# A change to a kernel

A Trainium2 kernel in raw Bass. Each change is traced through the code before it is run; then its result is given, and at the end why.

## The inputs

From the reference program:

~~~python
D_MODEL = 1024
BATCH = 1
SEQ = 512
DEPTH = 2
DEC_BATCH = 8
DEC_SEQ = 1
PAST_LEN = 2048
PAGE_SIZE = 128
N_HEADS = 8
N_KV_HEADS = 2
KV_GROUP = N_HEADS // N_KV_HEADS
ATTN_WIDTH = D_MODEL // 2
HEAD_DIM = ATTN_WIDTH // N_HEADS
ROPE_THETA = 500000.0
N_IDX_HEADS = 8
IDX_DIM = 64
TOPK_MAX = 256
Q_BLOCK = 128
POOL_WINDOWS = (2, 4, 8, 16)
N_POOL_GROUPS = len(POOL_WINDOWS)
POOL_WIDTH = D_MODEL - ATTN_WIDTH
POOL_GROUP_DIM = POOL_WIDTH // N_POOL_GROUPS
POOL_BUF = max(POOL_WINDOWS) - 1
D_FF = 2816
CONV_WIDTH = 3
RMS_EPS = 1e-6
SPLIT_SIZES = (ATTN_WIDTH, N_KV_HEADS * HEAD_DIM, N_KV_HEADS * HEAD_DIM,
               N_IDX_HEADS * IDX_DIM, IDX_DIM, N_IDX_HEADS, POOL_WIDTH)
IN_WIDTH = sum(SPLIT_SIZES)
kernel_name = "hymba_dsa_pool_convffn_step"
_drawn_inputs = setup_inputs
def setup_inputs(seed: int = 0) -> dict:
    key = jax.random.key(seed)
    ks = jax.random.split(key, 24)
    n_pages = PAST_LEN // PAGE_SIZE
    n_phys = (DEC_BATCH * n_pages * 5) // 4
    f32 = jnp.float32
    nrm = lambda k, shape, s=1.0: jax.random.normal(k, shape, f32) * s
    gain = lambda k: 1.0 + 0.05 * jax.random.normal(k, (DEPTH, D_MODEL), f32)
    page_table = jax.random.permutation(ks[7], n_phys)[:DEC_BATCH * n_pages].reshape(DEC_BATCH, n_pages).astype(jnp.int32)
    return {
        'x_prompt': nrm(ks[0], (BATCH, SEQ, D_MODEL)),
        'x_sample': nrm(ks[1], (DEC_BATCH, DEC_SEQ, D_MODEL)),
        'cache_k': nrm(ks[2], (DEPTH, n_phys, PAGE_SIZE, N_KV_HEADS, HEAD_DIM)),
        'cache_v': nrm(ks[3], (DEPTH, n_phys, PAGE_SIZE, N_KV_HEADS, HEAD_DIM)),
        'cache_idx_k': nrm(ks[4], (DEPTH, n_phys, PAGE_SIZE, IDX_DIM)),
        'state_pool': nrm(ks[5], (DEPTH, DEC_BATCH, POOL_BUF, POOL_WIDTH)),
        'state_conv': nrm(ks[6], (DEPTH, DEC_BATCH, CONV_WIDTH - 1, D_FF)),
        'page_table': page_table,
        'g_pre_mix': gain(ks[8]),
        'w_in': nrm(ks[9], (DEPTH, D_MODEL, IN_WIDTH), D_MODEL ** -0.5),
        'w_pool': nrm(ks[10], (DEPTH, N_POOL_GROUPS, POOL_GROUP_DIM, POOL_GROUP_DIM), POOL_GROUP_DIM ** -0.5),
        'pool_scale': 1.0 + 0.1 * nrm(ks[11], (DEPTH, POOL_WIDTH)),
        'w_out': nrm(ks[12], (DEPTH, D_MODEL, D_MODEL), D_MODEL ** -0.5),
        'g_post_mix': gain(ks[13]),
        'g_pre_ffn': gain(ks[14]),
        'w_gate': nrm(ks[15], (DEPTH, D_MODEL, D_FF), D_MODEL ** -0.5),
        'w_val': nrm(ks[16], (DEPTH, D_MODEL, D_FF), D_MODEL ** -0.5),
        'conv_w': nrm(ks[17], (DEPTH, CONV_WIDTH, D_FF), 0.5),
        'conv_b': nrm(ks[18], (DEPTH, D_FF), 0.02),
        'w_down': nrm(ks[19], (DEPTH, D_FF, D_MODEL), D_FF ** -0.5),
        'g_post_ffn': gain(ks[20]),
    }
def setup_inputs(seed=0):
    import zlib
    import numpy as np
    out = dict(_drawn_inputs(seed))
    spreads = {}
    factors = {'conv_b': 2.801}
    for name, (base, spread) in spreads.items():
        noise = np.random.default_rng([zlib.crc32(name.encode()), seed]).standard_normal(out[name].shape)
        drawn = base * np.exp(spread * noise) if base else spread * noise
        out[name] = __import__('jax').numpy.asarray(drawn.astype(out[name].dtype))
    for name, factor in factors.items():
        out[name] = (out[name] * factor).astype(out[name].dtype)
    return out
~~~

## The kernel

This version passes the check below. Parts that the changes do not touch are left out, as marked.

~~~python
from contextlib import ExitStack
import numpy as np
import concourse.bass as bass
# ... lines 4 to 9 stand in the diff
AX = mybir.AxisListType
P = 128
D_MODEL, SEQ, DEPTH, NB = 1024, 512, 2, 8
PAST, PAGE = 2048, 128
N_PHYS = 160
N_HEADS, HD = 8, 64
TOPK_P, TOPK_S = 128, 256
WINDOWS = (2, 4, 8, 16)
POOL_BUF = 15
D_FF = 2816
# ... lines 20 to 22 left out
KD = D_MODEL // P
NF = D_FF // P
TOK = SEQ + NB
HT = TOK // 2
NT = SEQ // P
NPG = PAST // PAGE
NPP = NPG // 2
KVW = 328
NEG = -3.0e38
TAKEN = -3.3e38
KEYS_BEFORE = {1: 0, 2: 256, 3: 640}
KEYS_ALL = 1152
# ... lines 35 to 43 left out
def constants():
    c = np.zeros((P, NCONST), np.float32)
    def put(name, a, rows=P):
        lo, hi = CO[name]
# ... lines 48 to 91 left out
    lo, hi = CO["bits"]
# ... lines 93 to 96 left out
QI_T, XP_T, Q_T, PM_T, WO_T, GV_T = 0, 4, 8, 12, 16, 24
DN_T = GV_T + 2 * NF
TILES = DN_T + KD
EVAC_DN = GV_T
EVACS = EVAC_DN + KD
C_WO, C_GV = 8, 12
C_DN = C_GV + NF
# ... lines 104 to 113 stand in the diff
        def __init__(self, name, per):
            self.sem, self.per = ctx.enter_context(nc.semaphore(name)), per
        def __call__(self, rnd, n):
            return self.sem, rnd * self.per + n
    class Steps(Signal):
# ... lines 119 to 123 left out
        def last(self):
            return self(self.rnd, self.n)
# ... lines 126 to 133 stand in the diff
            return C[0:rows, lo:hi]
        ident, ones = const("ident"), const("ones")
        xT = sb("xT", [P, KD, TOK])
        hT = sb("hT", [P, KD, TOK])
        moR = sb("moR", [P, KD * TOK])
        mo = moR[:, :].rearrange("p (k t) -> p k t", k=KD)
        yR = sb("yR", [P, NF * TOK])
        yT = yR[:, :].rearrange("p (k t) -> p k t", k=NF)
        W = sb("W", [P, 2, NF * P])
# ... lines 143 to 147 left out
        NAT = sb("NAT", [P, 5, KVW])
        kid = sb("kid", [P, 5, 2, HD])
        kT = sb("kT", [P, TOK])
        kiT = sb("kiT", [P, TOK])
        WI = sb("WI", [P, 5, 8])
        QQ = sb("QQ", [P, 8 * TOK])
# ... lines 154 to 160 stand in the diff
        ix = SQ0[0:16, 0:256].rearrange("p (w b i) -> p w b i", w=2, b=NB)
        ixf = SQ0[0:16, 256:384].rearrange("p (b i) -> p b i", b=NB)
# ... lines 163 to 169 stand in the diff
        gpm = sb("gpm", [P, KD])
        SUM = TS
        SEL = sb("SEL", [P, 3 * KEYS_ALL])
        SCT, WK, NOT = (SEL[:, i * KEYS_ALL:(i + 1) * KEYS_ALL] for i in range(3))
        M8 = sb("M8", [P, 2, 8])
        XPb = sb("XPb", [P, 4, POOL_BUF + SEQ])
        XS = sb("XS", [P, 4, NB])
        G = SEL[:, 0:2 * 522].rearrange("p (a t) -> p a t", a=2)
# ... lines 178 to 183 stand in the diff
        IK = yR[:, 0:64 * P].rearrange("p (j d) -> p j d", j=64)
        KG = yR[:, 0:16 * P].rearrange("p (j d) -> p j d", j=16)
        VG = yR[:, 2048:4096].rearrange("p (j d) -> p j d", j=16)
        KTS = yR[:, 4096:6144].rearrange("p (j d) -> p j d", j=16)
# ... lines 188 to 218 left out
        ps = ctx.enter_context(nc.psum_tensor("ps", [P, 8, 512], F32))
        def main(g):
            return ps[:, 2 * (g % 2):2 * (g % 2) + 2, 0:HT]
        def halves(ap):
            return ap.rearrange("p (f t) -> p f t", f=2)
        const_in = Signal("const_in", 0)
# ... lines 225 to 230 stand in the diff
        prep_ev = Signal("prep_ev", 4)
        x_ready = Signal("x_ready", 16)
        sq_ready = Signal("sq_ready", 16)
        sq_used = Signal("sq_used", 4 * (KD - 1))
        col_mm = Signal("col_mm", 4)
        col_var = Signal("col_var", 8)
        col_root = Signal("col_root", 4)
# ... lines 238 to 244 stand in the diff
        kid_ready = Signal("kid_ready", 1)
        kt_mm = Signal("kt_mm", 3)
        kt_ev = Signal("kt_ev", 4)
        tile_done = Signal("tile_done", TILES)
        evac = Signal("evac", EVACS)
        val_used = Signal("val_used", NF)
# ... lines 251 to 307 left out
        gate_ev = Signal("gate_ev", NF)
        conv_done = Signal("conv_done", NF)
        gelu_done = Signal("gelu_done", NF)
# ... lines 311 to 317 stand in the diff
        dve_step = Steps("dve_step", 231)
        passed = {e.engine: Signal(f"passed{i}", 0) for i, e in
                  enumerate((nc.sync, nc.gpsimd, nc.tensor, nc.scalar, nc.vector))}
        ffn_step = Steps("ffn_step", 5)
        pool_step = Signal("pool_step", 1)
        def gain(a, k):
            return V[:, 8 * a + k:8 * a + k + 1]
        G_PRE_MIX, G_POST_MIX, G_PRE_FFN, G_POST_FFN = range(4)
        def wslot(c):
            return W[:, c % 2, :]
# ... lines 328 to 331 left out
        def wait_alone(eng, sem, value):
            eng.wait_ge(sem, value)
            eng.sem_inc(passed[eng.engine].sem, 1)
# ... lines 335 to 337 left out
        def _(sp):
            sp.dma_start(C[:, :], A["consts"]).then_inc(const_in.sem, 16)
            sp.dma_start(PT[:, :, :].rearrange("p b j -> p (b j)"),
                         A["page_table"].rearrange("b j -> (b j)").partition_broadcast(P)).then_inc(const_in.sem, 16)
            sp.dma_start(x_rows, A["x_prompt"][0].rearrange("(t p) d -> p t d", p=P)).then_inc(x_in.sem, 16)
            sp.dma_start(xs_rows, A["x_sample"][:, 0, :]).then_inc(x_in.sem, 16)
            def layer(l):
                w_in = A["w_in"][l].rearrange("(k p) n -> p k n", p=P)
                def load(c):
                    s = w_in_slot[c % 2].sem
# ... lines 348 to 355 left out
                    elif c < 7:
                        for u in range(2):
                            for n in range(2):
                                c0 = Q0 + 256 * n + HD * (2 * (c - 5) + u)
                                d = P * u + HD * n
                                sp.dma_start(pair_w(c)[:, :, d:d + HD], w_in[:, :, c0:c0 + HD]).then_inc(s, 16)
# ... lines 362 to 383 left out
                sp.dma_start(v[102:124, :], A["conv_b"][l].rearrange("(k p) -> k p", p=P)).then_inc(vec_in.sem, 16)
                sp.dma_start(state_rows[0:NB * POOL_BUF, :], A["state_pool"][l].rearrange("b r c -> (b r) c")
                             ).then_inc(vec_in.sem, 16)
                sp.dma_start(conv_rows, A["state_conv"][l].rearrange("b j f -> (b j) f")).then_inc(vec_in.sem, 16)
                wait_alone(sp, *tile_done(l, 0))
# ... lines 389 to 392 left out
                for c in (3, 4):
                    wait_alone(sp, *tile_done(l, 2 * (c - 2)))
                    load(c)
                wait_alone(sp, *nat_ready(l, 1))
                for t, name in ((0, "prompt"), (4, "sample")):
# ... lines 398 to 405 left out
                    at = (lambda a, b: src[:, :, a:b]) if t == 0 else (lambda a, b: src[:, a:b])
                    sp.dma_start(kvd[0], at(0, 128)).then_inc(out_sync.sem, 16)
                    sp.dma_start(kvd[1], at(200, 328)).then_inc(out_sync.sem, 16)
                    sp.dma_start(kid_d, at(128, 192)).then_inc(out_sync.sem, 16)
                for c in (5, 6, 7):
                    wait_alone(sp, *tile_done(l, 2 * (c - 2)))
                    load(c)
                wait_alone(sp, *tile_done(l, PM_T))
                load(8)
                sp.dma_start(O["new_pool_sample"][l, :, 0:14, :], A["state_pool"][l, :, 1:15, :]
                             ).then_inc(out_sync.sem, 16)
                sp.dma_start(O["new_conv_sample"][l, :, 0, :], A["state_conv"][l, :, 1, :]
                             ).then_inc(out_sync.sem, 16)
                wait_alone(sp, *pout_ev(l, 1))
                sp.dma_start(O["new_pool_prompt"][l, 0], POUT[0:15, :]).then_inc(out_sync.sem, 16)
                sp.dma_start(O["new_pool_sample"][l, :, 14, :], POUT2[:, :]).then_inc(out_sync.sem, 16)
                wait_alone(sp, *tile_done(l, WO_T))
                load(9)
# ... lines 424 to 451 stand in the diff
                wait_alone(sp, *y_ev(0, 2 * t + 2))
                sp.dma_start(O["y_prompt"][0, t * P:(t + 1) * P, :], x_rows[:, t, :]).then_inc(y_out.sem, 16)
# ... lines 454 to 460 stand in the diff
            k_rows = A["cache_k"].rearrange("l n r h d -> (l n r) (h d)")
            v_rows = A["cache_v"].rearrange("l n r h d -> (l n r) (h d)")
            gp.wait_ge(tables.sem, 3)
            gp.wait_ge(x_turned.sem, KD)
            def cos_part(l, j):
                wait_alone(gp, *evac(l, Q_T - 4 + j + 1))
# ... lines 467 to 469 left out
            def add_updates(l, at):
                for k in range(KD):
                    wait_alone(gp, *upd(l, at + k + 1))
                    nc.gpsimd.tensor_tensor(xT[:, k, :], xT[:, k, :], mo[:, k, :], ALU.add
                                            ).then_inc(x_ready.sem, 1)
            def layer(l):
                wait_alone(gp, *tile_done(l, 0))
# ... lines 477 to 484 left out
                for j in range(4):
                    wait_alone(gp, *evac(l, XP_T + j + 1))
# ... lines 487 to 527 left out
        def _(pe):
            mm, turn = nc.tensor.matmul, nc.tensor.transpose
# ... lines 530 to 539 left out
            def token_sums(l, n):
                pe.wait_ge(*sq_used(l, (KD - 1) * (n + 1)))
# ... lines 542 to 545 left out
            def along_tokens(l, n):
                pe.wait_ge(*col_ready(l, n + 1))
                for t in range(5):
                    a, b = t * P, min(t * P + P, TOK)
                    for f in range(2):
                        lo, hi = max(a, f * HT), min(b, (f + 1) * HT)
                        if lo < hi:
                            last = mm(ps[:, 4 + f, lo - f * HT:hi - f * HT], rcol[0:b - a, t:t + 1].broadcast_to([b - a, P]),
                                      ident[0:b - a, lo - a:hi - a], start=True, stop=True)
                last.then_inc(row_mm.sem, 1)
            def arrived(l, c):
                pe.wait_ge(*w_in_slot[c % 2](l, 16 * dmas_before(c)))
            def product(g, lhsT, rhs, nk, extras=None, before=None):
                for k in range(nk):
                    if before:
                        before(k)
                    for f in range(2):
                        last = mm(ps[:, 2 * (g % 2) + f, 0:HT], lhsT(k), rhs[:, k, f * HT:(f + 1) * HT],
                                  start=(k == 0), stop=(k == nk - 1))
                    if extras and k % 2 == 1 and k < nk - 1:
                        extras.pop(0)()
# ... lines 567 to 572 stand in the diff
                turn(ps[:, 7, 0:124], vec_rows[0:124, :], ident[0:124, 0:124])
                rows = NB * POOL_BUF
# ... lines 575 to 582 left out
                for t in range(5):
                    m, bank = (P, t) if t < NT else (NB, 6)
                    pe.wait_ge(*(evac(l, 0) if t < NT else prep_ev(l, 4)))
                    for k in range(KD):
                        if t == 0:
                            pe.wait_ge(*h_ready(l, k + 1))
# ... lines 589 to 597 left out
                def partner(j):
                    pe.wait_ge(*evac(l, (QI_T if j < 4 else Q_T - 4) + j + 1))
# ... lines 600 to 610 left out
                for j in range(4):
                    if j % 2 == 0:
                        arrived(l, 1 + j // 2)
                    pe.wait_ge(*(kv_ev(l, 2 + 2 * j) if j < 2 else evac(l, j - 1)))
# ... lines 615 to 811 left out
                pe.wait_ge(*o_ev(l, NT))
                pe.wait_ge(*so_ev(l, 2))
                pe.wait_ge(*qk_used(l, UNITS))
                for m in range(KD):
                    if m % 2 == 0:
                        arrived(l, C_WO + m // 2)
                    if m >= 2:
                        pe.wait_ge(*evac(l, WO_T + m - 1))
# ... lines 820 to 860 stand in the diff
                layer(l)
            for n in range(10):
                t, half = divmod(n, 2)
                m = P if t < NT else NB
                if n == 0:
                    pe.wait_ge(*x_ready(DEPTH, KD))
# ... lines 867 to 872 left out
        def _(act):
            def copy(out, in_):
                return nc.scalar.activation(out, in_, ACT.Copy)
            for k in range(KD):
# ... lines 877 to 879 left out
                copy(xT[:, k, SEQ:TOK], ps[:, b + 1, 0:NB]).then_inc(x_ready.sem, 1)
            def roots(l, n):
                act.wait_ge(*col_var(l, 2 * n + 2))
                nc.scalar.activation(rcol[:, :], rcol[:, :], ACT.Sqrt).then_inc(col_root.sem, 1)
# ... lines 884 to 908 stand in the diff
                roots(l, 0)
                act.wait_ge(*col_ready(l, 1))
                act.wait_ge(*out_sync(l, 0))
# ... lines 912 to 918 left out
                def q_copy(j, g):
                    act.wait_ge(*tile_done(l, g + 1))
# ... lines 921 to 923 left out
                    copy(halves(QZ[:, j % 2, :]), main(g)).then_inc(evac.sem, 1)
# ... lines 925 to 931 left out
                copy(kiT[:, 0:SEQ], ps[:, 4, :]).then_inc(kt_ev.sem, 1)
                act.wait_ge(*kt_mm(l, 2))
                copy(kT[:, 0:SEQ], ps[:, 5, :]).then_inc(kt_ev.sem, 1)
                act.wait_ge(*kt_mm(l, 3))
                copy(kiT[:, SEQ:TOK], ps[:, 7, 0:NB]).then_inc(kt_ev.sem, 1)
                copy(kT[:, SEQ:TOK], ps[:, 7, 8:8 + NB]).then_inc(kt_ev.sem, 1)
# ... lines 938 to 948 left out
                lo, hi = slice(0, 64), slice(64, 128)
# ... lines 950 to 952 left out
                copy(low[:, 0], qiT[lo, :, SEQ:TOK]).then_inc(qib_ev.sem, 1)
# ... lines 954 to 983 left out
                copy(qb[lo, :, 0:4].rearrange("p b j -> p j b"), qT[lo, :, SEQ:TOK]).then_inc(qib_ev.sem, 1)
                copy(qb[hi, :, 4:8].rearrange("p b j -> p j b"), qT[hi, :, SEQ:TOK]).then_inc(qib_ev.sem, 1)
# ... lines 986 to 993 left out
                def probs_copied(i):
# ... lines 995 to 998 left out
                    copy(ART[:, i % 2, 0:n], ps[:, 4 + i % 2, 0:n]).then_inc(pt_ev.sem, 1)
# ... lines 1000 to 1013 left out
                for q in range(4):
                    act.wait_ge(*ks_mm(l, q + 1))
                    copy(KTS[:, 4 * q:4 * q + 4, :].rearrange("p j d -> p (j d)"), ps[:, 3, :]).then_inc(ks_ev.sem, 1)
                act.wait_ge(*qs_mm(l, 1))
                copy(sc2[:, :], ps[:, 3, 0:P]).then_inc(qs_ev.sem, 1)
                act.wait_ge(*qs_mm(l, 3))
                copy(SA[:, 0:256], ps[0:64, 3, P:3 * P]).then_inc(qs_ev.sem, 1)
# ... lines 1021 to 1024 left out
                copy(pT2[:, :, :].rearrange("p t c -> p (t c)"), ps[:, 3, 0:P]).then_inc(sp_ev.sem, 1)
                copy(pn[:, :], ps[0:8, 3, P:P + 64]).then_inc(sp_ev.sem, 1)
                act.wait_ge(*so_mm(l, 1))
                for n in range(2):
# ... lines 1029 to 1038 stand in the diff
                    act.wait_ge(*conv_done(l, i + 1))
                    if not first:
                        act.wait_ge(*val_used(l, i - 1))
                    nc.scalar.activation(GE[:, u, :], CV[:, u, :], ACT.Gelu_apprx_tanh).then_inc(gelu_done.sem, 1)
                    act.wait_ge(*co_mm(l, i + 1))
# ... lines 1044 to 1056 stand in the diff
            for n in range(10):
                t, half = divmod(n, 2)
                act.wait_ge(y_mm.sem, n + 1)
                dst = x_rows[:, t, :] if t < NT else xs_rows
                m = P if t < NT else NB
                copy(dst[0:m, 512 * half:512 * half + 512], ps[0:m, n % 4, :]).then_inc(y_ev.sem, 1)
        @block.vector
# ... lines 1064 to 1070 stand in the diff
            nc.vector.memset(rcol[:, :], 1.0)
            dve.wait_ge(const_in.sem, 32)
            for g in range(2):
                r = slice(64 * g, 64 * g + 64)
                ts(idxI[r, :, :], PT[r, :, g:NPG:2], 64.0, const("row64")[r], ALU.mult, ALU.add
# ... lines 1076 to 1087 stand in the diff
                    ts(rcol[0:r, c], ps[0:r, 4, 300:305][:, c], 1.0 / D_MODEL, EPS, ALU.mult, ALU.add
# ... lines 1089 to 1096 stand in the diff
                    stt(halves(mo[:, k, :]), halves(mo[:, k, :]), gain(a, k), ps[:, 4:6, 0:HT], ALU.mult, ALU.mult
                        ).then_inc(upd.sem, 1)
            def layer(l):
                st = dve_step
                st.begin(l)
# ... lines 1102 to 1107 stand in the diff
                st.add(tt(cosR, const("cosT"), rstd[:, :], ALU.mult))
                st.add(tt(sinR, const("sinT"), rstd[:, :], ALU.mult))
# ... lines 1110 to 1118 left out
                then_wait(tt(r4[3], x1, s, ALU.mult))
                tt(x1, r4[0], r4[1], ALU.subtract)
                tt(x2, r4[2], r4[3], ALU.add).then_inc(nat_ready.sem, 1)
                ts(WI[:, :, :], NAT[:, :, 192:200], 8 ** -0.5, None, ALU.mult).then_inc(nat_ready.sem, 1)
# ... lines 1123 to 1125 left out
                def rope(j):
# ... lines 1127 to 1129 left out
                    if j < 4:
                        dve.wait_ge(*evac(l, QI_T + j + 1))
                        tt(QC[:, j % 2, :], QZ[:, j % 2, :], cosR, ALU.mult).then_inc(qc_ready.sem, 1)
                    dve.wait_ge(*rot_mm(l, j + 1))
                    tt(halves(TS[:, :]), ps[:, 6:8, 0:HT], halves(sinR), ALU.mult).then_inc(rot_used.sem, 1)
                    dve.wait_ge(*rot_used(l, j + 1))
                    dve.wait_ge(*qc_ready(l, j + 1))
                    tt(dst, TS[:, :], QC[:, j % 2, :], ALU.add).then_inc(rope_done.sem, 1)
# ... lines 1138 to 1150 left out
                def best(t, r):
                    lo, n = KEYS_BEFORE[t], P * (t + 1)
# ... lines 1153 to 1155 left out
                def taken(t, r):
                    lo, n = KEYS_BEFORE[t], P * (t + 1)
# ... lines 1158 to 1160 left out
                def chosen(t):
                    lo, n = KEYS_BEFORE[t], P * (t + 1)
# ... lines 1163 to 1286 left out
                def pick_e():
                    dve.wait_ge(*list_ev(l, 1))
                    then_wait(stt(ixf[:, :, :], ix[:, 0], float(PAGE), ix[:, 1], ALU.mult, ALU.add))
# ... lines 1290 to 1322 left out
                then_wait(tt(tmp8[:, :], ps[0:64, 3, 400:408], const("diag", 64), ALU.mult))
# ... lines 1324 to 1326 left out
                then_wait(stt(SA[:, 255:256], snegc, NEG, SA[:, 255:256], ALU.mult, ALU.add))
                nc.vector.tensor_reduce(sm[:, 0:1], SA[:, :], AX.X, ALU.max, negate=True).then_inc(ss_ready.sem, 1)
                dve.wait_ge(*se_ready(l, 1))
                then_wait(nc.vector.reciprocal(sm[:, 2:3], sm[:, 1:2]))
                ts(PA[:, :], PA[:, :], sm[:, 2:3], None, ALU.mult).then_inc(sp_ready.sem, 1)
# ... lines 1332 to 1345 stand in the diff
                        (lambda at: V[:, bass.ds(i + at, 1)])
                    w0, w1, w2, bias = (col(a) for a in (36, 36 + NF, 36 + 2 * NF, 102))
# ... lines 1348 to 1353 stand in the diff
                    else:
                        dve.wait_ge(*conv_done(l, i - 1))
                        dve.wait_ge(*co_mm(l, i - 1))
                    tt(halves(G[:, u, 2:522]), main(0), halves(rstd[:, :]), ALU.mult).then_inc(gate_ev.sem, 1)
                    dve.wait_ge(*gate_ev(l, i + 1))
                    if not first:
                        dve.wait_ge(*gelu_done(l, i - 1))
                    fs.add(ts(cv[:, 0:SEQ], g[:, 0:SEQ], w0, bias, ALU.mult, ALU.add))
                    fs.add(ts(cv[:, SEQ:TOK], cs[:, :, 0], w0, bias, ALU.mult, ALU.add))
                    dve.wait_ge(*fs.last())
                    fs.add(stt(cv[:, 0:SEQ], g[:, 1:SEQ + 1], w1, cv[:, 0:SEQ], ALU.mult, ALU.add))
# ... lines 1365 to 1370 stand in the diff
                    fs.end()
                    dve.wait_ge(*tile_done(l, i * 2 + (GV_T + 2)))
# ... lines 1373 to 1384 stand in the diff
    "y_prompt": (1, SEQ, D_MODEL), "y_sample": (NB, 1, D_MODEL),
    "new_k_prompt": (DEPTH, 1, SEQ, 2, HD), "new_v_prompt": (DEPTH, 1, SEQ, 2, HD),
    "new_ik_prompt": (DEPTH, 1, SEQ, HD), "new_pool_prompt": (DEPTH, 1, POOL_BUF, 512),
# ... lines 1388 to 1392 left out
def kernel(**inputs):
# ... lines 1394 to 1398 left out
    A = {n[3:]: nc.dram_tensor(n, a.shape, mybir.dt.from_np(a.dtype), kind="ExternalInput").ap()
         for n, a in arrays.items()}
    O = {n: nc.dram_tensor(f"out_{n}", s, F32, kind="ExternalOutput").ap() for n, s in _SHAPES.items()}
# ... lines 1402 to 1405 left out
~~~

## The check

Each version is built for the chip and then run in the instruction-level simulator with its race detector on. The run must end, and the outputs must be finite and agree with the reference within bounds. A version can fail by a data race, a semaphore race, a deadlock, NaN or inf, wrong values, a read of memory that it has not written, or a refusal by the build. The simulator fills memory that was never written with NaN and refuses most reads of bytes that still belong to an earlier tile.

## Change 1, to the kernel above

~~~diff
--- before.py
+++ after.py
@@ -4,6 +4,7 @@
 from concourse import mybir
 F32 = mybir.dt.float32
 BF16 = mybir.dt.bfloat16
+F32R = mybir.dt.float32r
 I32 = mybir.dt.int32
 ALU = mybir.AluOpType
 ACT = mybir.ActivationFunctionType
@@ -104,10 +105,11 @@
 CHUNKS = C_DN + KD
 CHUNK_DMAS = {0: 3, 1: 1, 2: 1, 3: 1, 4: 1, 5: 4, 6: 4, 7: 1, 8: 3, 9: 3, 10: 3, 11: 3}
 def dmas_before(c):
-    return sum(CHUNK_DMAS.get(i, 2 if i < C_DN else 1) for i in range(c % 2, c + 1, 2))
+    return sum(CHUNK_DMAS.get(i, 1) for i in range(c % 2, c + 1, 2))
 SLOT_DMAS = (dmas_before(CHUNKS - 2), dmas_before(CHUNKS - 1))
 UNITS = NT * N_HEADS
 BITS = 31
+SPLITS = 2 * NF + 2 * KD
 def build(nc, A, O, scratch):
     ctx = ExitStack()
     class Signal:
@@ -126,8 +128,12 @@
         def end(self):
             assert self.n == self.per, (self.sem, self.n)
     with ctx:
+        place = {}
         def sb(name, shape, dt=F32):
+            place[name] = -(-nc.sbuf_base // 32) * 32
             return ctx.enter_context(nc.sbuf_tensor(name, shape, dt))
+        def rounded(name, shape):
+            return nc.alloc_sbuf_tensor_at(name + "_r", shape, F32R, offset=place[name])
         C = sb("C", [P, NCONST])
         def const(name, rows=P):
             lo, hi = CO[name]
@@ -154,7 +160,8 @@
         qiT = QQ[:, 0:4 * TOK].rearrange("p (k t) -> p k t", k=4)
         qT = QQ[:, 4 * TOK:].rearrange("p (k t) -> p k t", k=4)
         conv_rows = QQ[0:16, 0:D_FF]
-        QZ = sb("QZ", [P, 2, TOK])
+        QZC = sb("QZC", [P, 4 * TOK])
+        QZ, QC = (QZC[:, a:a + 2 * TOK].rearrange("p (a t) -> p a t", a=2) for a in (0, 2 * TOK))
         SQ = sb("SQ", [P, 4, TOK])
         RB = SQ[:, :, 0:SEQ]
         SQ0 = SQ[:, 0, :]
@@ -163,7 +170,6 @@
         ixi = SQ0[0:16, 384:512].bitcast(I32).rearrange("p (b i) -> p b i", b=NB)
         sc2 = SQ[:, 1, 0:P]
         pT2 = SQ[:, 1, P:2 * P].rearrange("p (t c) -> p t c", t=2)
-        QC = sb("QC", [P, 2, TOK])
         TS = sb("TS", [P, TOK])
         rstd = sb("rstd", [P, TOK])
         rcol = sb("rcol", [P, 5])
@@ -178,6 +184,20 @@
         CV = SEL[:, 1044:1044 + 2 * TOK].rearrange("p (a t) -> p a t", a=2)
         GE = SEL[:, 2084:2084 + 2 * TOK].rearrange("p (a t) -> p a t", a=2)
         CVO = QQ[32:42, 0:D_FF]
+        flat = {n: rounded(n, [P, size]) for n, size in
+                (("W", 2 * NF * P), ("hT", KD * TOK), ("moR", KD * TOK), ("yR", NF * TOK), ("QZC", 4 * TOK),
+                 ("SQ", 4 * TOK), ("XPb", 4 * (POOL_BUF + SEQ)), ("QQ", 8 * TOK), ("SEL", 3 * KEYS_ALL),
+                 ("NAT", 5 * KVW), ("kid", 10 * HD), ("kT", TOK), ("kiT", TOK))}
+        def tile_of(name, a):
+            return flat[name][:, a * TOK:(a + 1) * TOK]
+        def lower_w(slot, a, b):
+            return flat["W"][:, slot * NF * P + a:slot * NF * P + b]
+        WH = [flat["QZC"], flat["SQ"]]
+        DH = [[[(0, flat["QZC"][:, 0:16 * P], 16)], [(16, flat["QQ"][:, D_FF:D_FF + 6 * P], 6)]],
+              [[(0, flat["XPb"][:, 0:16 * P], 16)],
+               [(16, flat["QQ"][:, D_FF + 6 * P:D_FF + 10 * P], 4), (20, flat["SEL"][:, 6 * TOK:6 * TOK + 2 * P], 2)]]]
+        YH = [tile_of(n, a) for n, tiles in (("NAT", range(3)), ("kid", range(1)), ("kT", range(1)), ("kiT", range(1)),
+                                             ("SEL", range(6)), ("hT", range(8)), ("SQ", range(2, 4))) for a in tiles]
         POUT, POUT2 = QZ[0:15, 0, 0:512], QZ[0:NB, 1, 0:512]
         S, S2, J, J2, SA, PA = (yR[0:64, 6144 + 257 * i:6401 + 257 * i] for i in range(6))
         posI = yR[:, 7686:8070].bitcast(I32).rearrange("p (a c) -> p a c", a=3)
@@ -225,6 +245,7 @@
         x_in = Signal("x_in", 0)
         x_turned = Signal("x_turned", 0)
         w_in_slot = [Signal("w_in_slot0", 16 * SLOT_DMAS[0]), Signal("w_in_slot1", 16 * SLOT_DMAS[1])]
+        w_val_slot = [Signal(f"w_val_slot{u}", 16 * NF // 2) for u in range(2)]
         vec_in = Signal("vec_in", 16 * 9)
         pages_in = Signal("pages_in", 16 * 64)
         prep_mm = Signal("prep_mm", 1)
@@ -238,7 +259,13 @@
         col_ready = Signal("col_ready", 4)
         row_mm = Signal("row_mm", 4)
         rstd_ready = Signal("rstd_ready", 2)
-        h_ready = Signal("h_ready", 16)
+        h_ready = Signal("h_ready", KD)
+        hhi_ready = Signal("hhi_ready", KD)
+        hlo_ready = Signal("hlo_ready", KD)
+        whi_ready = Signal("whi_ready", SPLITS)
+        wlo_ready = Signal("wlo_ready", SPLITS)
+        yhi_ready = Signal("yhi_ready", NF)
+        ylo_ready = Signal("ylo_ready", NF)
         kv_mm = Signal("kv_mm", 5)
         kv_ev = Signal("kv_ev", 5)
         nat_ready = Signal("nat_ready", 2)
@@ -311,7 +338,8 @@
         y_ready = val_used
         co_mm = Signal("co_mm", NF)
         co_ev = Signal("co_ev", NF)
-        out_sync = Signal("out_sync", 16 * 12)
+        out_conv = Signal("out_conv", 16 * 2)
+        out_sync = Signal("out_sync", 16 * 10)
         y_mm = Signal("y_mm", 0)
         y_ev = Signal("y_ev", 0)
         y_out = Signal("y_out", 0)
@@ -424,28 +452,33 @@
                 for c in (10, 11):
                     wait_alone(sp, *tile_done(l, WO_T + 2 * (c - 9)))
                     load(c)
-                def gate_value(i, slot):
-                    d = W[:, slot, 0:2048].rearrange("p (a k n) -> p a k n", a=2, k=KD)
-                    for a, name in enumerate(("w_gate", "w_val")):
-                        sp.dma_start(d[:, a], A[name][l].rearrange("(k p) (i n) -> p k i n", p=P, n=P)[:, :, i, :]
-                                     ).then_inc(w_in_slot[slot].sem, 16)
-                wait_alone(sp, *tile_done(l, WO_T + 6))
-                gate_value(0, 0)
-                wait_alone(sp, *tile_done(l, WO_T + 8))
-                gate_value(1, 1)
-                with sp.Fori(1, NF // 2) as i:
+                def gate_or_value(i, slot, a):
+                    d = W[:, slot, 1024 * a:1024 * (a + 1)].rearrange("p (k n) -> p k n", k=KD)
+                    w = A[("w_gate", "w_val")[a]][l].rearrange("(k p) (i n) -> p k i n", p=P, n=P)
+                    sp.dma_start(d, w[:, :, i, :]).then_inc((w_in_slot, w_val_slot)[a][slot].sem, 16)
+                def down(m, slot):
+                    sp.dma_start(wslot(slot)[:, :].rearrange("p (k n) -> p k n", k=NF),
+                                 A["w_down"][l].rearrange("(k p) (m n) -> p k m n", p=P, n=P)[:, :, m, :]
+                                 ).then_inc(w_in_slot[slot].sem, 16)
+                for i in range(2):
+                    wait_alone(sp, *tile_done(l, WO_T + 6 + 2 * i))
+                    for a in range(2):
+                        gate_or_value(i, i, a)
+                with sp.Fori(1, NF // 2) as r:
                     for u in range(2):
-                        wait_alone(sp, tile_done.sem, l * TILES + i * 4 + (GV_T - 4 + 2 * u + 2))
-                        gate_value(i * 2 + u, u)
-                with sp.Fori(0, KD // 2) as m:
+                        for a in range(2):
+                            wait_alone(sp, tile_done.sem, l * TILES + r * 4 + (GV_T - 4 + 2 * u + a + 1))
+                            gate_or_value(r * 2 + u, u, a)
+                for m in range(2):
+                    wait_alone(sp, *tile_done(l, DN_T - 2 + 2 * m))
+                    down(m, m)
+                with sp.Fori(1, KD // 2) as m:
                     for u in range(2):
                         wait_alone(sp, tile_done.sem, l * TILES + m * 2 + (DN_T - 1 + u))
-                        sp.dma_start(wslot(u)[:, :].rearrange("p (k n) -> p k n", k=NF),
-                                     A["w_down"][l].rearrange("(k p) (m n) -> p k m n", p=P, n=P)[:, :, m * 2 + u, :]
-                                     ).then_inc(w_in_slot[u].sem, 16)
+                        down(m * 2 + u, u)
                 wait_alone(sp, *co_ev(l, NF))
-                sp.dma_start(O["new_conv_prompt"][l, 0], CVO[0:2, :]).then_inc(out_sync.sem, 16)
-                sp.dma_start(O["new_conv_sample"][l, :, 1, :], CVO[2:10, :]).then_inc(out_sync.sem, 16)
+                sp.dma_start(O["new_conv_prompt"][l, 0], CVO[0:2, :]).then_inc(out_conv.sem, 16)
+                sp.dma_start(O["new_conv_sample"][l, :, 1, :], CVO[2:10, :]).then_inc(out_conv.sem, 16)
             with sp.Fori(0, DEPTH) as l:
                 layer(l)
             for t in range(NT):
@@ -454,7 +487,8 @@
             wait_alone(sp, *y_ev(0, 10))
             sp.dma_start(O["y_sample"][:, 0, :], xs_rows).then_inc(y_out.sem, 16)
             sp.wait_ge(y_out.sem, 16 * 5)
-            sp.wait_ge(out_sync.sem, 16 * 12 * DEPTH)
+            sp.wait_ge(out_sync.sem, 16 * 10 * DEPTH)
+            sp.wait_ge(out_conv.sem, 16 * 2 * DEPTH)
         @block.gpsimd
         def _(gp):
             page_pairs = A["cache_idx_k"].rearrange("l n (r e) d -> (l n r) (e d)", e=2)
@@ -567,6 +601,15 @@
                 last.then_inc(tile_done.sem, 1)
                 if extras:
                     extras.pop(0)()
+            def product_in_parts(g, hi, lo, xhi, xlo, nk, before=None):
+                for k in range(nk):
+                    if before:
+                        before(k)
+                    for n, (w, x) in enumerate(((hi, xhi), (hi, xlo), (lo, xhi))):
+                        for f in range(2):
+                            last = mm(ps[:, 2 * (g % 2) + f, 0:HT], w(k), x(k)[:, f * HT:(f + 1) * HT],
+                                      start=(k == 0 and n == 0), stop=(k == nk - 1 and n == 2))
+                last.then_inc(tile_done.sem, 1)
             def layer(l):
                 pe.wait_ge(*vec_in(l, 16 * 9))
                 pe.wait_ge(*co_ev(l, 0))
@@ -820,41 +863,49 @@
                     tile8(WO_T + m, C_WO + m // 2, m % 2)
                 token_sums(l, 1)
                 along_tokens(l, 1)
-                def gate_value(i, r, u, first):
-                    slot = w_in_slot[u]
-                    pe.wait_ge(slot.sem, l * slot.per + r * 32 + 16 * (dmas_before(C_GV - 2 + u) + 2))
-                    w = W[:, u, 0:2048].rearrange("p (a k n) -> p a k n", a=2, k=KD)
-                    def h_there(k):
-                        pe.wait_ge(*h_ready(l, KD + k + 1))
-                    if first and u == 0:
+                def gate_value(i, u, first):
+                    def parts(g, before=None):
+                        pe.wait_ge(*wlo_ready(l, i * 2 + (g + 1)))
+                        product_in_parts(g, lambda k: WH[u][:, 1024 * g + P * k:1024 * g + P * (k + 1)],
+                                         lambda k: lower_w(u, 1024 * g + P * k, 1024 * g + P * (k + 1)),
+                                         lambda k: tile_of("moR", k), lambda k: tile_of("hT", k), KD, before)
+                    at_start = first and u == 0
+                    if at_start:
                         pe.wait_ge(*evac(l, GV_T))
                     else:
                         pe.wait_ge(*gate_ev(l, i))
-                    product(0, lambda k: w[:, 0, k, :], hT, KD, before=h_there if first and u == 0 else None)
-                    if first and u == 0:
+                    parts(0, (lambda k: pe.wait_ge(*hlo_ready(l, k + 1))) if at_start else None)
+                    if at_start:
                         token_sums(l, 2)
                     else:
                         pe.wait_ge(*val_used(l, i))
-                    product(1, lambda k: w[:, 1, k, :], hT, KD,
-                            before=(lambda k: along_tokens(l, 2) if k == 3 else None) if first and u == 0 else None)
+                    parts(1, (lambda k: along_tokens(l, 2) if k == 3 else None) if at_start else None)
                     pe.wait_ge(*gate_ev(l, i + 1))
                     if not first:
                         pe.wait_ge(*co_ev(l, i - 1))
                     turn(ps[0:10, 6 + u, 0:P], G[:, u, 512:522], ident).then_inc(co_mm.sem, 1)
                 for u in range(2):
-                    gate_value(u, 0, u, True)
+                    gate_value(u, u, True)
                 with pe.Fori(1, NF // 2) as r:
                     for u in range(2):
-                        gate_value(r * 2 + u, r, u, False)
+                        gate_value(r * 2 + u, u, False)
                 for m in range(KD):
-                    arrived(l, C_DN + m)
                     if m < 2:
                         pe.wait_ge(*val_used(l, NF))
                         pe.wait_ge(*gate_ev(l, NF))
                     else:
                         pe.wait_ge(*evac(l, EVAC_DN + m - 1))
-                    c = C_DN + m
-                    product(DN_T + m, lambda k: wslot(c)[:, k * P:(k + 1) * P], yT, NF)
+                    def there(k):
+                        if k in (0, 16):
+                            pe.wait_ge(*wlo_ready(l, 2 * NF + 2 * m + (2 if k else 1)))
+                        if m == 0:
+                            pe.wait_ge(*ylo_ready(l, k + 1))
+                    def upper(k):
+                        for k0, at, n in DH[m % 2][0] + DH[m % 2][1]:
+                            if k0 <= k < k0 + n:
+                                return at[:, P * (k - k0):P * (k - k0 + 1)]
+                    product_in_parts(DN_T + m, upper, lambda k: lower_w(m % 2, k * P, (k + 1) * P),
+                                     lambda k: YH[k], lambda k: tile_of("yR", k), NF, there)
                 token_sums(l, 3)
                 along_tokens(l, 3)
             with pe.Fori(0, DEPTH) as l:
@@ -884,25 +935,30 @@
             def rstd_copied(l, n):
                 act.wait_ge(*row_mm(l, n + 1))
                 copy(halves(rstd[:, :]), ps[:, 4:6, 0:HT]).then_inc(rstd_ready.sem, 1)
+            def squares_at(n, k):
+                return SQ[:, k % (2 if n == 3 else 4), :]
             def square_free(l, n, k):
-                if k >= 4:
-                    act.wait_ge(*sq_used(l, (KD - 1) * n + max(k - 4, 1)))
-            def h_and_squares(l, n, gain_of):
+                room = 2 if n == 3 else 4
+                if k >= room:
+                    act.wait_ge(*sq_used(l, (KD - 1) * n + max(k - room, 1)))
+            def h_and_squares(l, n, gain_of, h, signal):
                 for k in range(KD):
                     act.wait_ge(*x_ready(l, 4 * n + k + 1))
-                    nc.scalar.activation(hT[:, k, :], xT[:, k, :], ACT.Copy, scale=gain_of(k)).then_inc(h_ready.sem, 1)
+                    nc.scalar.activation(h(k), xT[:, k, :], ACT.Copy, scale=gain_of(k)).then_inc(signal.sem, 1)
                     square_free(l, n, k)
-                    nc.scalar.activation(SQ[:, k % 4, :], xT[:, k, :], ACT.Square).then_inc(sq_ready.sem, 1)
+                    nc.scalar.activation(squares_at(n, k), xT[:, k, :], ACT.Square).then_inc(sq_ready.sem, 1)
+            def upper(out, in_, signal):
+                copy(out, in_).then_inc(signal.sem, 1)
             def output_tile(l, n, g, k):
                 act.wait_ge(*tile_done(l, g + 1))
                 square_free(l, n, k)
                 copy(halves(mo[:, k, :]), main(g))
-                nc.scalar.activation(halves(SQ[:, k % 4, :]), main(g), ACT.Square).then_inc(evac.sem, 1)
+                nc.scalar.activation(halves(squares_at(n, k)), main(g), ACT.Square).then_inc(evac.sem, 1)
             def layer(l):
                 act.wait_ge(*prep_mm(l, 1))
                 copy(gpm[:, :], ps[:, 7, KD * G_PRE_MIX:KD * (G_PRE_MIX + 1)]).then_inc(prep_ev.sem, 1)
                 act.wait_ge(*prep_ev(l, 1))
-                h_and_squares(l, 0, lambda k: gpm[:, k:k + 1])
+                h_and_squares(l, 0, lambda k: gpm[:, k:k + 1], lambda k: hT[:, k, :], h_ready)
                 copy(V[:, 0:124], ps[:, 7, 0:124]).then_inc(prep_ev.sem, 1)
                 copy(prevs[:, :], ps[:, 7, P:P + 32]).then_inc(prep_ev.sem, 1)
                 copy(conv_T[:, :, :].rearrange("p i c -> p (i c)"), ps[:, 6, 0:16 * NF]).then_inc(prep_ev.sem, 1)
@@ -1029,10 +1085,37 @@
                     r = slice(64 * n, 64 * n + 64)
                     o = ps[r, 3, 256:320].rearrange("p (b h) -> p h b", b=NB)
                     copy(hT[r, 0:4, SEQ:TOK], o[:, 4 * n:4 * n + 4, :]).then_inc(so_ev.sem, 1)
+                def upper_weights(i, r, u, a, first=False):
+                    if a:
+                        act.wait_ge(w_val_slot[u].sem, l * w_val_slot[u].per + r * 16 + 16)
+                    else:
+                        act.wait_ge(w_in_slot[u].sem, l * w_in_slot[u].per + r * 16 + 16 * (dmas_before(C_GV - 2 + u) + 1))
+                    if not first:
+                        act.wait_ge(*tile_done(l, i * 2 + (GV_T - 4 + a + 1)))
+                    upper(WH[u][:, 1024 * a:1024 * (a + 1)], W[:, u, 1024 * a:1024 * (a + 1)], whi_ready)
+                def upper_down(m):
+                    act.wait_ge(*w_in_slot[m % 2](l, 16 * dmas_before(C_DN + m)))
+                    if m < 2:
+                        act.wait_ge(*tile_done(l, DN_T - 2 + 2 * m))
+                    for part in DH[m % 2]:
+                        for k0, at, n in part:
+                            last = copy(at, wslot(m)[:, P * k0:P * (k0 + n)])
+                        last.then_inc(whi_ready.sem, 1)
+                def upper_y(tiles):
+                    for k in tiles:
+                        act.wait_ge(*val_used(l, k + 1))
+                        upper(YH[k], yT[:, k, :], yhi_ready)
                 for m in range(KD):
+                    if m == KD - 1:
+                        act.wait_ge(*out_sync(l, 16 * 10))
+                        for a in range(2):
+                            upper_weights(0, 0, 0, a, True)
                     output_tile(l, 1, WO_T + m, m)
                 roots(l, 1)
-                h_and_squares(l, 2, lambda k: gain(G_PRE_FFN, k))
+                h_and_squares(l, 2, lambda k: gain(G_PRE_FFN, k), lambda k: tile_of("moR", k), hhi_ready)
+                act.wait_ge(*sq_used(l, (KD - 1) * 3))
+                for a in range(2):
+                    upper_weights(1, 0, 1, a, True)
                 roots(l, 2)
                 rstd_copied(l, 2)
                 def gate_tile(i, u, first):
@@ -1044,13 +1127,30 @@
                     out = CVO[:, :].rearrange("p (i n) -> p i n", n=P)
                     copy(out[:, i:i + 1, :] if isinstance(i, int) else out[:, bass.ds(i, 1), :],
                          ps[0:10, 6 + u, 0:P].rearrange("p (a n) -> p a n", a=1)).then_inc(co_ev.sem, 1)
-                for u in range(2):
-                    gate_tile(u, u, True)
-                with act.Fori(1, NF // 2) as r:
+                gate_tile(0, 0, True)
+                for a in range(2):
+                    upper_weights(2, 1, 0, a)
+                gate_tile(1, 1, True)
+                with act.Fori(1, NF // 2 - 1) as r:
                     for u in range(2):
+                        for a in range(2):
+                            upper_weights(r * 2 + (u + 1), r + u, 1 - u, a)
                         gate_tile(r * 2 + u, u, False)
+                upper_weights(NF - 1, NF // 2 - 1, 1, 0)
+                upper_y(range(0, 3))
+                upper_weights(NF - 1, NF // 2 - 1, 1, 1)
+                gate_tile(NF - 2, 0, False)
+                upper_y(range(3, 6))
+                gate_tile(NF - 1, 1, False)
+                upper_down(0)
+                act.wait_ge(*val_used(l, NF))
+                act.wait_ge(*tile_done(l, DN_T))
+                upper_y(range(6, NF))
+                upper_down(1)
                 for m in range(KD):
                     output_tile(l, 3, DN_T + m, m)
+                    if m + 2 < KD:
+                        upper_down(m + 2)
                 roots(l, 3)
             with act.Fori(0, DEPTH) as l:
                 layer(l)
@@ -1064,7 +1164,6 @@
         def _(dve):
             tt, ts, stt = nc.vector.tensor_tensor, nc.vector.tensor_scalar, nc.vector.scalar_tensor_tensor
             nc.vector.memset(NAT[:, :, :], 0.0)
-            nc.vector.memset(XPb[:, :, 0:POOL_BUF], 0.0)
             nc.vector.memset(qib[:, :, :], 0.0)
             nc.vector.memset(qb[:, :, :], 0.0)
             nc.vector.memset(base[:, :], 0.0)
@@ -1076,12 +1175,15 @@
                    ).then_inc(tables.sem, 1)
             nc.vector.tensor_copy(phys[:, :, :, :], PT[:, :, :].rearrange("p b (j two) -> p two b j", two=2)
                                   ).then_inc(tables.sem, 1)
-            def sum_squares(l, n, ready):
+            def sum_squares(l, n, ready, before=None):
                 for k in range(1, KD):
+                    if before:
+                        before(k)
                     dve.wait_ge(*ready(k))
                     if k >= 2:
                         dve.wait_ge(*sq_used(l, (KD - 1) * n + k - 1))
-                    tt(SUM[:, :], (SUM if k >= 2 else SQ[:, 0])[:, :], SQ[:, k % 4, :], ALU.add).then_inc(sq_used.sem, 1)
+                    tt(SUM[:, :], (SUM if k >= 2 else SQ[:, 0])[:, :], SQ[:, k % (2 if n == 3 else 4), :], ALU.add
+                       ).then_inc(sq_used.sem, 1)
             def inverse_root(l, n):
                 dve.wait_ge(*col_mm(l, n + 1))
                 for r, c in ((P, slice(0, NT)), (NB, slice(NT, NT + 1))):
@@ -1089,8 +1191,8 @@
                        ).then_inc(col_var.sem, 1)
                 dve.wait_ge(*col_root(l, n + 1))
                 nc.vector.reciprocal(rcol[:, :], rcol[:, :]).then_inc(col_ready.sem, 1)
-            def update(l, n, a, ready):
-                sum_squares(l, n, ready)
+            def update(l, n, a, ready, before=None):
+                sum_squares(l, n, ready, before)
                 inverse_root(l, n)
                 dve.wait_ge(*row_mm(l, n + 1))
                 for k in range(KD):
@@ -1102,6 +1204,7 @@
                 def then_wait(ins):
                     st.add(ins)
                     wait_alone(dve, *st.last())
+                nc.vector.memset(XPb[:, :, 0:POOL_BUF], 0.0)
                 sum_squares(l, 0, lambda k: sq_ready(l, k + 1))
                 inverse_root(l, 0)
                 dve.wait_ge(*rstd_ready(l, 1))
@@ -1332,14 +1435,41 @@
                 dve.wait_ge(*sp_ready(l, 1))
                 ts(pnd[:, :], const("diag", 64), PA[:, 256:257], None, ALU.mult).then_inc(sp_ready.sem, 1)
                 st.add(ts(base[:, :], base[:, :], float(N_PHYS * PAGE), None, ALU.add))
-                update(l, 1, G_POST_MIX, lambda k: evac(l, WO_T + k + 1))
-                sum_squares(l, 2, lambda k: sq_ready(l, KD + k + 1))
+                def lower_weights(i, u, a):
+                    dve.wait_ge(*whi_ready(l, i * 2 + (a + 1)))
+                    at = slice(1024 * a, 1024 * (a + 1))
+                    tt(lower_w(u, at.start, at.stop), W[:, u, at], WH[u][:, at], ALU.subtract
+                       ).then_inc(wlo_ready.sem, 1)
+                def lower_down(m):
+                    for p, part in enumerate(DH[m % 2]):
+                        dve.wait_ge(*whi_ready(l, 2 * NF + 2 * m + p + 1))
+                        for k0, at, n in part:
+                            last = tt(lower_w(m % 2, P * k0, P * (k0 + n)), wslot(m)[:, P * k0:P * (k0 + n)], at,
+                                      ALU.subtract)
+                        last.then_inc(wlo_ready.sem, 1)
+                def lower_y(tiles):
+                    for k in tiles:
+                        dve.wait_ge(*yhi_ready(l, k + 1))
+                        tt(tile_of("yR", k), yT[:, k, :], YH[k], ALU.subtract).then_inc(ylo_ready.sem, 1)
+                def lower_h(k):
+                    dve.wait_ge(*hhi_ready(l, k + 1))
+                    stt(tile_of("hT", k), xT[:, k, :], gain(G_PRE_FFN, k), tile_of("moR", k), ALU.mult,
+                        ALU.subtract).then_inc(hlo_ready.sem, 1)
+                def before_add(k):
+                    if k == KD - 1:
+                        for a in range(2):
+                            lower_weights(0, 0, a)
+                update(l, 1, G_POST_MIX, lambda k: evac(l, WO_T + k + 1), before_add)
+                lower_h(0)
+                sum_squares(l, 2, lambda k: sq_ready(l, KD + k + 1), lower_h)
+                for a in range(2):
+                    lower_weights(1, 1, a)
                 inverse_root(l, 2)
                 for u in range(2):
                     ms = nc.vector.memset(G[:, u, 0:2], 0.0)
                 then_wait(ms)
                 st.end()
-                def conv_tile(i, u, rnd, first):
+                def conv_tile(i, u, rnd, first, split_next=True):
                     fs = ffn_step
                     fs.begin(rnd * 2 + u)
                     col = (lambda at: V[:, at + i:at + i + 1]) if isinstance(i, int) else \
@@ -1348,6 +1478,8 @@
                     cs = conv_T[:, i:i + 1, :] if isinstance(i, int) else conv_T[:, bass.ds(i, 1), :]
                     cs = cs.rearrange("p a (b j) -> p (a b) j", j=2)
                     g, cv = G[:, u, :], CV[:, u, :]
+                    if split_next:
+                        lower_weights(i + 1, 1 - u, 0)
                     dve.wait_ge(*tile_done(l, i * 2 + (GV_T + 1)))
                     if first:
                         dve.wait_ge(*rstd_ready(l, 2))
@@ -1365,6 +1497,8 @@
                     fs.add(stt(cv[:, SEQ:TOK], cs[:, :, 1], w1, cv[:, SEQ:TOK], ALU.mult, ALU.add))
                     dve.wait_ge(*fs.last())
                     stt(cv[:, :], g[:, 2:TOK + 2], w2, cv[:, :], ALU.mult, ALU.add).then_inc(conv_done.sem, 1)
+                    if split_next:
+                        lower_weights(i + 1, 1 - u, 1)
                     dve.wait_ge(*gelu_done(l, i + 1))
                     fs.add(tt(GE[:, u, :], GE[:, u, :], rstd[:, :], ALU.mult))
                     dve.wait_ge(*fs.last())
@@ -1373,12 +1507,20 @@
                     y = yT[:, i:i + 1, :] if isinstance(i, int) else yT[:, bass.ds(i, 1), :]
                     tt(y.rearrange("p a (f t) -> p (a f) t", f=2), halves(GE[:, u, :]), main(1), ALU.mult
                        ).then_inc(val_used.sem, 1)
-                for u in range(2):
-                    conv_tile(u, u, l * (NF // 2), True)
-                with dve.Fori(1, NF // 2) as r:
+                conv_tile(0, 0, l * (NF // 2), True, False)
+                conv_tile(1, 1, l * (NF // 2), True)
+                with dve.Fori(1, NF // 2 - 1) as r:
                     for u in range(2):
                         conv_tile(r * 2 + u, u, l * (NF // 2) + r, False)
-                update(l, 3, G_POST_FFN, lambda k: evac(l, EVAC_DN + k + 1))
+                last = l * (NF // 2) + (NF // 2 - 1)
+                conv_tile(NF - 2, 0, last, False)
+                lower_y(range(6))
+                conv_tile(NF - 1, 1, last, False, False)
+                lower_down(0)
+                lower_y(range(6, NF))
+                lower_down(1)
+                update(l, 3, G_POST_FFN, lambda k: evac(l, EVAC_DN + k + 1),
+                       lambda k: lower_down(k + 1) if k + 1 < KD else None)
             with dve.Fori(0, DEPTH) as l:
                 layer(l)
 _SHAPES = {
~~~

### Trace

1. The hunks in order.
 - `F32R` is added. `dmas_before` defaults to 1. `SPLITS = 60`.
 - `place`, `rounded`: second float32r names over existing SBUF bytes.
 - QZ and QC are joined in QZC, 2080 columns.
 - New views `flat`, `WH`, `DH`, `YH` lie over W, hT, moR, yR, QZC, SQ, XPb, QQ, SEL, NAT, kid, kT, kiT.
 - New semaphores are `w_val_slot`, `hhi/hlo/whi/wlo/yhi/ylo_ready`. `h_ready` counts 8. `out_sync` goes from 12 to 10 DMAs, and `out_conv` gets 2.
 - SP: gate and value loads are separate, and the first two down loads are unrolled. The conv outputs increment `out_conv`.
 - PE: `product_in_parts` for gate, value and down, banks 0 to 3.
 - ACT: upper parts, and two SQ slots for n == 3.
 - DVE: lower parts, and the XPb memset moved into the layer.

2. Slot counts. `C_GV = 12`, `C_DN = 34`. For i=0 the gate wait is `16 * (dmas_before(10) + 1)`; for i=2 it is 16 more. The even slot gets 11 gate loads, and then `dmas_before(34)` covers the first down. Each `w_val_slot` gets 11 loads, matching `16 * NF // 2`. The reload of r=1, u=0, a=0 waits `GV_T + 1`, the gate tile of i=0; a=1 waits `GV_T + 2`. Down m=0 waits `DN_T - 2`, which is both tiles of i=20. Down m=2 waits `DN_T + 1`. Every wait matches the last reader of its slot.

3. Are the parts counted rightly? Gate/value i, a is number `2i + a + 1`, up to 44. Down m adds two, so 45 to 60, equal to SPLITS. PE waits `2 * NF + 2 * m + 1` at k=0 and +2 at k=16; the DH parts hold tiles 0-15 and 16-21. YH has 3+1+1+1+6+8+2 = 22 tiles. These counts close.

4. Sizes of the views. NAT: 1560 of 1640. SEL: tiles to 3120 and DH to 3376 of 3456. XPb: 2048 of 2108. QQ: 2816 to 3584 and 3584 to 4096 of 4160. WH: 2048 of 2080. None exceeds its tensor.

5. Operands. `product_in_parts` multiplies float32r by float32r into one bank, 260 columns. Start is only at k=0, n=0 and stop only at the last product, so hi·hi + hi·lo + lo·hi accumulates. Each float32r byte is written under that name: upper by ACT, lower by DVE. The in-place subtraction on W follows `whi_ready`, after ACT has read it.

6. Early tiles. Is QZC free when ACT writes WH[0] before WO tile 7? POUT and POUT2 lie in QZ and are read by DMA. `act.wait_ge(*out_sync(l, 16 * 10))` waits for all ten: 6 key/value, 2 state, 2 pool. WH[1] over SQ waits `sq_used` 21, all sums of n=2. hT is written by `lower_h` only after the WO tiles were evacuated. PE waits `hlo_ready`, which follows hhi on the same tile. These close.

7. Middle trip, r=5. ACT prepares i=11 with r=5 in slot 1, runs gate_tile 10, prepares i=12 with r=6 in slot 0, then gate_tile 11. DVE in conv_tile 10 takes lower(11, a=0), produces conv_done 11, then lower(11, a=1). ACT's upper(11, a=1) needs the value tile of i=9, and that needs only work before conv_tile 10. No cycle.

8. Last trips. ACT: upper 21 a=0, y 0-2, upper 21 a=1, gate_tile 20, y 3-5, gate_tile 21, upper_down 0, y 6-21, upper_down 1. DVE: conv 20, lower_y 0-5, conv 21, lower_down 0, lower_y 6-21, lower_down 1. Each DVE wait has its ACT producer earlier. YH 6-11 cover G, CV and GE; `val_used(l, NF)`, the last `co_mm` and `tile_done(l, DN_T)` precede them. YH 12-21 cover hT and SQ, free at DN_T.

9. Squares for n=3. Two slots: k=2 waits `sq_used` 22, k=3 waits 22, k=4 waits 23. DVE at k=1 first takes lower_down(2), whose upper part follows output_tile 0; at k=2 lower_down(3) follows output_tile 1. No cycle appears.

10. Second layer on reused buffers. XPb padding is again zeroed by the moved memset; PE's last read of XPb lies before `row_mm` number 4, which DVE has waited for. DVE's `col_var` and `col_ready` come after the memset and ACT waits on both before its XPb copies, so readers behind those copies see zeros. NAT rows 8 and up of tile 4 now hold finite upper parts in place of zeros; the transposed sample results are taken as `0:NB`, so stale rows do not enter.

11. What did the shrunken `out_sync` guard? Before, `act.wait_ge(*out_sync(l, 0))` at l=1 needed 192, twelve DMAs, with the two reads of CVO among them. Now it needs 160, and the CVO reads increment only `out_conv`. Its only wait is `sp.wait_ge(out_conv.sem, 16 * 2 * DEPTH)` after both layers. The name is new, so no unprinted, unchanged line can wait on it.

12. Do CVO's bytes change before that? `CVO = QQ[32:42, 0:D_FF]`. In layer 1 rope writes its `dst` in the qiT area, `QQ[:, 0:4 * TOK]`, on all partitions: columns 0 to 2080 of partitions 32-41. That write follows the `evac`, `rot_mm` and `qc_ready` chains. None contains completion of layer 0's `O["new_conv_prompt"]` or `O["new_conv_sample"]` DMAs. SP does not wait on them either, and issuing from one queue is not completion.

13. Could a later DMA on the same queue stand in? The Trainium skill's DMA page says that within one queue of one engine a completing later descriptor implies earlier ones have finished reading, and that completion is not FIFO per issuing engine. Layer 1's `conv_rows` load, 16 rows, would go over all 16 engines and PE waits on `vec_in`. That makes corrupted data unlikely on the chip. The page names the completion semaphore as the ordering an author has, and here no semaphore carries it. Whether the race detector credits queue order for reads is not shown.

14. Weighing. Counts, sizes and order of split parts close, and no deadlock was found. The open point is layer 0's conv output DMA reading `CVO` against layer 1's rope write into QQ, unordered by any semaphore since `out_conv` left the layer's first wait. It is an ordering gap on every schedule, though far apart in time. A data race report in the second layer is the likelier end; a pass follows if queue order is credited.

Verdict before the run: it fails with a data race (chance of passing: 43 in 100).

### Result

The version read memory that it had not written, or went out of bounds.

~~~text
RuntimeError: Attempt to read data for sbuf tensor NAT (id: 17) accessed memory that's potentially conflicting with
  - NAT_r_58 (line 136, 
~~~

## Trying a fix

The message, cut after `NAT_r_58 (line 136,`, says that a read under `NAT` met bytes owned by its float32r view. `YH` takes columns 0 to 1559 of that view, and `upper_y` writes them on 128 partitions. Tile 4 of `NAT` starts at 4 * 328 = 1312, yet layer 1's sample projection likely rewrites only its first 8 partitions. `ts(WI[:, :, :], NAT[:, :, 192:200], ...)` reads columns 1504 to 1511 on all of them, and the key rotation likely reads more. The change moved the `XPb` memset into `layer` but left that of `NAT` before the loop. A repair must rewrite these rows under `NAT` every layer; one memset beside that of `XPb` serves every reader. Steps 11 to 13 name a second lost guard: nothing waits on `out_conv` before `CVO` is overwritten in `QQ`, so ACT's layer-start wait has to include it.

~~~diff
--- before.py
+++ after.py
@@ -966,4 +966,5 @@
                 act.wait_ge(*col_ready(l, 1))
                 act.wait_ge(*out_sync(l, 0))
+                act.wait_ge(*out_conv(l, 0))
                 for t in range(5):
                     m, bank = (P, t) if t < NT else (NB, 6)
@@ -1164,5 +1165,4 @@
         def _(dve):
             tt, ts, stt = nc.vector.tensor_tensor, nc.vector.tensor_scalar, nc.vector.scalar_tensor_tensor
-            nc.vector.memset(NAT[:, :, :], 0.0)
             nc.vector.memset(qib[:, :, :], 0.0)
             nc.vector.memset(qb[:, :, :], 0.0)
@@ -1205,4 +1205,5 @@
                     st.add(ins)
                     wait_alone(dve, *st.last())
+                nc.vector.memset(NAT[:, :, :], 0.0)
                 nc.vector.memset(XPb[:, :, 0:POOL_BUF], 0.0)
                 sum_squares(l, 0, lambda k: sq_ready(l, k + 1))
~~~

The memset follows DVE's waits on `yhi_ready` and the fourth `row_mm`, so the writers and readers of the view are done; the output DMAs were counted by ACT's wait for 160. It precedes `col_ready`, which ACT awaits before its later copies. The added wait needs 0, then 32, and layer 1's increments come after it, so no count or deadlock changes. The main risk is a fault in left-out layer 1 lines; a pass is likelier. Chance of passing: 77 in 100.

The patched version passed the check.

The run reported only the read of `NAT`; the patched version was not run on a chip. The memset cures it. "A repair must rewrite these rows" is too strong: reading tile 4 on 8 partitions only, or moving the third `YH` tile, could do. "has to include it" is wrong: ring order, told below, already places the reads of `CVO` before the write. What the sample projection rewrites and the rotation reads were guesses at left-out lines.

## Why change 1 failed

The check's own rule decides: most reads of bytes last written under another tensor's name are refused until the bytes are rewritten under the name that reads them. Before the change nothing but `NAT` named these bytes, so the zeros written once before the layer loop stayed readable in both layers.

The `CVO` gap follows another rule. Within one ring a later packet's write comes after an earlier packet's read. Layer 1's `conv_rows` load is issued from the same queue after the `out_conv` DMAs, and its 16 rows spread over all 16 engines. PE waits for it in `vec_in`, and rope waits for PE in `rot_mm`. So the reads of `CVO` are ordered before rope's write, without a wait on `out_conv`.

On a chip the rows outside the sample's 8 would hold finite stale values. Whether any result uses them is not settled, because the readers of `WI` and most readers of `NAT` are left out; harm was not run.

The trace in hindsight. Step 10 reached the place: "NAT rows 8 and up of tile 4 now hold finite upper parts in place of zeros". It then asked only whether the values reach a result and closed it with "stale rows do not enter". The name of the last writer was not tested, though the check states that rule. Step 5 tested names in one direction only, float32r readers against float32r writers. The printed `WI` line reads tile 4 on all partitions. With the inference that layer 1 rewrites only 8 of them, it points to the refusal before a run; the message as printed does not name the line that read. Step 10 also left out that columns 0 to 247 of the tile are affected and the rest are not.

Step 14 ranked the `CVO` gap first and called it unordered "on every schedule". Step 13 had the facts that close it: one queue, a later load on all 16 engines, and a wait on its semaphore. It called them merely unlikely to fail and left queue order open for the detector. Its "here no semaphore carries it" is false: `vec_in` does. The patched version carries the extra wait, so its pass does not test that gap.

To carry over. When a second named tensor is laid over a buffer inside a layer loop, compute which bytes the next layer does not rewrite under the old name, and look for any read of them under that name. A memset placed before the loop serves later layers only as long as no other name writes its bytes.
